# A change to a kernel

A Trainium2 kernel in raw Bass. Each change is traced through the code before it is run; then its result is given, and at the end why.

## The inputs

From the reference program:

~~~python
D_MODEL = 1024
BATCH = 1
SEQ = 512
DEPTH = 2
N_MIXERS = 2
N_A_LAYERS = (DEPTH + 1) // 2
N_B_LAYERS = DEPTH // 2
RMS_EPS = 1e-6
GLA_HEADS = 4
GLA_DK = D_MODEL // 2 // GLA_HEADS
GLA_DV = D_MODEL // GLA_HEADS
GLA_GATE_RANK = 16
GLA_TAU = 16.0
GLA_CHUNK = 64
GLA_IN = 2 * GLA_HEADS * GLA_DK + 2 * GLA_HEADS * GLA_DV + GLA_GATE_RANK
SWA_HEAD_DIM = 64
SWA_Q_HEADS = D_MODEL // SWA_HEAD_DIM
SWA_KV_HEADS = 2
SWA_GROUP = SWA_Q_HEADS // SWA_KV_HEADS
SWA_WINDOW = 128
SWA_BLOCK = 128
ROPE_THETA = 500000.0
ROPE_DIM = SWA_HEAD_DIM // 4
SWA_IN = (SWA_Q_HEADS + 2 * SWA_KV_HEADS) * SWA_HEAD_DIM
PEER_HEADS = 8
PEER_N_KEYS = 128
PEER_N_EXPERTS = PEER_N_KEYS * PEER_N_KEYS
PEER_QDIM = 128
PEER_HALF = PEER_QDIM // 2
PEER_TOPK = 16
PEER_TOKEN_BLOCK = 128
kernel_name = "hybrid_gla_swa_peer_trunk"
_drawn_inputs = setup_inputs
def setup_inputs(seed: int = 0) -> dict:
    key = jax.random.key(seed)
    ks = jax.random.split(key, 20)
    f32 = jnp.float32
    D = D_MODEL
    def w(k, shape, fan_in):
        return jax.random.normal(k, shape, f32) * (fan_in ** -0.5)
    def gain(k, shape):
        return 1.0 + 0.02 * jax.random.normal(k, shape, f32)
    return {
        "x": jax.random.normal(ks[0], (BATCH, SEQ, D), f32),
        "positions": jnp.broadcast_to(jnp.arange(SEQ, dtype=jnp.int32), (BATCH, SEQ)),
        "ln_mix": gain(ks[1], (DEPTH, D)),
        "ln_ffn": gain(ks[2], (DEPTH, D)),
        "gla_w_in": w(ks[3], (N_A_LAYERS, D, GLA_IN), D),
        "gla_w_alpha": w(ks[4], (N_A_LAYERS, GLA_GATE_RANK, GLA_HEADS * GLA_DK), GLA_GATE_RANK),
        "gla_b_alpha": 0.1 * jax.random.normal(ks[5], (N_A_LAYERS, GLA_HEADS * GLA_DK), f32),
        "gla_norm": gain(ks[6], (N_A_LAYERS, GLA_HEADS, GLA_DV)),
        "gla_w_out": w(ks[7], (N_A_LAYERS, GLA_HEADS * GLA_DV, D), GLA_HEADS * GLA_DV),
        "swa_w_in": w(ks[8], (N_B_LAYERS, D, SWA_IN), D),
        "swa_b_in": 0.02 * jax.random.normal(ks[9], (N_B_LAYERS, SWA_IN), f32),
        "swa_q_norm": gain(ks[10], (N_B_LAYERS, SWA_HEAD_DIM)),
        "swa_k_norm": gain(ks[11], (N_B_LAYERS, SWA_HEAD_DIM)),
        "swa_sinks": 0.5 * jax.random.normal(ks[12], (N_B_LAYERS, SWA_Q_HEADS), f32),
        "swa_w_out": w(ks[13], (N_B_LAYERS, SWA_Q_HEADS * SWA_HEAD_DIM, D), SWA_Q_HEADS * SWA_HEAD_DIM),
        "swa_b_out": 0.02 * jax.random.normal(ks[14], (N_B_LAYERS, D), f32),
        "peer_w_q": w(ks[15], (DEPTH, D, PEER_HEADS * PEER_QDIM), D),
        "peer_keys": w(ks[16], (DEPTH, PEER_HEADS, 2, PEER_N_KEYS, PEER_HALF), PEER_HALF),
        "peer_u": w(ks[17], (DEPTH, PEER_N_EXPERTS, D), D),
        "peer_v": w(ks[18], (DEPTH, PEER_N_EXPERTS, D), D),
    }
def setup_inputs(seed=0):
    import zlib
    import numpy as np
    out = dict(_drawn_inputs(seed))
    spreads = {}
    factors = {'ln_ffn': 8.0,
     'gla_norm': 5.104,
     'swa_b_in': 3.134,
     'swa_q_norm': 8.0,
     'swa_k_norm': 8.0,
     'swa_sinks': 148.375,
     'swa_b_out': 3.37,
     'peer_w_q': 3.1,
     'peer_keys': 3.089,
     'peer_u': 3.403,
     'peer_v': 3.084}
    for name, (base, spread) in spreads.items():
        noise = np.random.default_rng([zlib.crc32(name.encode()), seed]).standard_normal(out[name].shape)
        drawn = base * np.exp(spread * noise) if base else spread * noise
        out[name] = __import__('jax').numpy.asarray(drawn.astype(out[name].dtype))
    for name, factor in factors.items():
        out[name] = (out[name] * factor).astype(out[name].dtype)
    return out
~~~

## The kernel

This version passes the check below. Parts that the changes do not touch are left out, as marked.

~~~python
from contextlib import ExitStack
from itertools import chain
import numpy as np
import concourse.bass as bass
from concourse import mybir
F32 = mybir.dt.float32
U32 = mybir.dt.uint32
I32 = mybir.dt.int32
ALU = mybir.AluOpType
ACT = mybir.ActivationFunctionType
AX = mybir.AxisListType.X
P = 128
D = 1024
SEQ = 512
BLOCKS = SEQ // P
KT = D // P
EPS = 1e-6
HEADS_A, DK, DV, CHUNK, RANK, TAU = 4, 128, 256, 64, 16, 16.0
HEADS_Q, HEADS_KV, HD, WINDOW = 16, 2, 64, 128
GROUP = HEADS_Q // HEADS_KV
ROPE_HALF = HD // 4 // 2
THETA = 500000.0
HEADS_P, KEYS, HALF, TOPK = 8, 128, 64, 16
# ... lines 24 to 29 left out
SLOTS = 9
STAGES = 2 * BLOCKS
STRIP = 256
STRIPS = (20, 13)
RESIDENT = 9
CUTS = 2
CUT = 8 // CUTS
STREAMED = tuple(s - RESIDENT for s in STRIPS)
PARTS = 4
PART = HEADS_P // PARTS
# ... lines 40 to 42 left out
FREED = [[e for event in events for e in [None] * (CUTS - 1) + [event]] for events in DONE]
# ... lines 44 to 66 left out
TURN_OF = {n: turn for turn, n in enumerate(TURNED)}
# ... lines 68 to 121 left out
            "pick27": 17, "pick30": 21, "pick31": 21, "pick32": 21, "pick33": 23, "pick34": 23, "pick35": 26,
            "pick36": 29, "pick37": 29},
# ... lines 124 to 136 stand in the diff
    "act": [f"gexp{j}" for j in range(PARTS)],
    "dve": [f"{w}{j}" for j in range(PARTS) for w in ("seen", "gshift", "experts")],
}
ATTEND = {
    "pe": ["s0", "s1", "pT0", "s2", "o0", "pT1", "s3", "o1", "pT2", "o2", "pT3", "o3"],
    "act": ["p0", "p1", "pT0", "p2", "pT1", "p3", "pT2", "pT3"],
# ... lines 143 to 157 stand in the diff
    def __init__(self, kind, p):
        self.kind, self.p = kind, p
        self.layer = 0 if kind == "gla" else 1
        self.first = isinstance(p, int) and p == 0
    def value(self, engine, event):
        if event in CHOSEN[engine]:
# ... lines 164 to 171 left out
        before = 0 if self.layer == 0 else BLOCKS * per[0]
# ... lines 173 to 177 left out
class Steps:
    def __init__(self, eng, sem, passed):
        self.eng, self.sem, self.passed, self.n = eng, sem, passed, 0
    def restart(self):
        alone(self.eng, self.passed)
        self.eng.sem_clear(self.sem)
        self.n = 0
    def mark(self, ins):
        self.n += 1
        ins.then_inc(self.sem, 1)
    def settle(self):
        if self.n:
            self.eng.wait_ge(self.sem, self.n)
# ... lines 191 to 193 left out
def build(nc, x, positions, gain_mix, gain_ffn, strips0, strips1, w_lr, w_alpha, b_alpha, gla_gain,
# ... lines 195 to 197 left out
    h1 = nc.dram_tensor("h1", [SEQ, D], F32, kind="Internal").ap()
    with ExitStack() as ctx:
        def sb(name, shape, dt=F32):
            return ctx.enter_context(nc.sbuf_tensor(name, shape, dt))
        def sem(name):
            return ctx.enter_context(nc.semaphore(name))
# ... lines 204 to 215 left out
        xc = sb("xc", [P, D])
        actT = sb("actT", [P, KT, P])
        past = sb("past", [P, D])
        ident = sb("ident", [P, P])
# ... lines 220 to 227 left out
        ggla = sb("ggla", [P, KT])
# ... lines 229 to 234 left out
        mx = sb("mx", [P, 3, HEADS_Q])
        acc = ctx.enter_context(nc.psum_tensor("acc", [P, D], F32))
        ps = ctx.enter_context(nc.psum_tensor("ps", [P, 6, 512], F32))
        got = [sem(f"got{s}") for s in range(SLOTS)]
        used = [sem(f"used{s}") for s in range(SLOTS)]
        dotted = sem("dotted")
        gelued = sem("gelued")
        weighed = sem("weighed")
        diag_ready = sem("diag_ready")
        side_begun = sem("side_begun")
        side_folded = sem("side_folded")
        acc_taken = sem("acc_taken")
# ... lines 247 to 253 stand in the diff
        gain_loaded = sem("gain_loaded")
        small_loaded = sem("small_loaded")
        bias_loaded = sem("bias_loaded")
        res_loaded = [sem(f"res_loaded{i}") for i in range(RESIDENT)]
        slot_loaded = [sem(f"slot_loaded{c}") for c in range(CUTS)]
        ring_loaded = [sem(f"ring_loaded{i}") for i in range(SLOTS)]
        strip_used = sem("strip_used")
        consts_loaded = sem("consts_loaded")
        consts_late = sem("consts_late")
        keys_loaded = sem("keys_loaded")
        consts_made = sem("consts_made")
        consts_act = sem("consts_act")
        consts_dve = sem("consts_dve")
        N_CONST_LOADS, N_CONST_LATE = 3, 4
        N_CONST_MADE = 14
        def area(lo, *dims):
            n = int(np.prod(dims))
            v = arena[:, lo:lo + n]
            if len(dims) == 2:
                return v.rearrange("p (a b) -> p a b", a=dims[0])
            if len(dims) == 3:
                return v.rearrange("p (a b c) -> p a b c", a=dims[0], b=dims[1])
            return v
        y_sb = area(0, D)
        h_next = area(5 * D, D)
        hn = area(5 * D, KT, P)
# ... lines 280 to 286 stand in the diff
        g_enb = area(2560, HEADS_A, P)
        attnT = area(2560, HEADS_A, P)
        g_t = area(3072, HEADS_A, P)
        g_kft = area(3072, HEADS_A, DK)
        g_b = area(3584, HEADS_A, P)
        g_ef = area(4096, HEADS_A, P)
        g_qd = area(4608, HEADS_A, P)
# ... lines 294 to 300 stand in the diff
        invf = area(4760, ROPE_HALF)
        s_qk = area(0, HEADS_Q + HEADS_KV, HD)
# ... lines 303 to 308 left out
        s_o = area(4224, HEADS_Q, HD)
        bias_q = arena[0:1, 2048:2048 + D]
        bias_kv = arena[0:1, 4624:4624 + STRIP]
        bias_out = arena[0:1, 0:D]
        pqT = area(0, HEADS_P, P)
# ... lines 314 to 318 left out
        keysT = area(2048, HEADS_P, KEYS)
# ... lines 320 to 328 left out
        state0 = past[:, 0:D].rearrange("p (h v) -> p h v", h=HEADS_A)
        kT = past[:, 0:2 * 2 * P].rearrange("p (h t) -> p h t", h=HEADS_KV)
        vv = past[:, 4 * P:6 * P].rearrange("p (b n) -> p b n", b=2)
        def two_banks(a, b):
            return ps[:, a:b + 1, :].rearrange("p a n -> p (a n)")
        def said_by(eng, who, prep, event):
            eng.wait_ge((chosen if event in CHOSEN[who] else said)[who], prep.value(who, event))
# ... lines 336 to 349 left out
        def pq0(prep):
            return 16 if prep.layer == 0 else 9
        def released(eng, n):
            eng.wait_ge(used[n % SLOTS], n // SLOTS + 1)
        def began_by(eng, who, event):
            eng.wait_ge(chosen[who], HEAD_START[who].index(event) + 1)
# ... lines 356 to 382 left out
        def _(sp):
            def freed(prep, n):
                event = FREED[prep.layer][n]
                if event is None:
                    sp.wait_ge(strip_used, prep.strips_used(n))
                else:
                    said_by(sp, "pe", prep, event)
            def load_block(prep):
                src = x if prep.layer == 0 else h1
                stage = prep.p + BLOCKS * prep.layer
                if stage == 1:
                    sp.wait_ge(side_begun, 1)
                elif stage:
                    released(sp, pick_number(stage - 1, 0, VECTOR[kind_of(stage - 1)][0][0]))
                if prep.layer == 1:
                    sp.wait_ge(stored, prep.p * 16 + 17)
                sp.dma_start(xc[:], src[prep.p * P:(prep.p + 1) * P, :]).then_inc(x_loaded, 16)
                if prep.layer == 0:
                    if stage:
                        said_by(sp, "pe", before(prep), "scores3")
                    sp.dma_start(walpha, w_alpha).then_inc(small_loaded, 16)
                else:
                    said_by(sp, "pe", before(prep), "scores3")
                    sp.dma_start(bias_q, b_in[:, 0:D]).then_inc(small_loaded, 16)
                    sp.dma_start(bias_kv, b_in[:, D:D + STRIP]).then_inc(small_loaded, 16)
# ... lines 408 to 420 left out
            def load_streamed(prep):
                if prep.layer == 1:
                    said_by(sp, "pe", prep, "o3")
                    sp.dma_start(bias_out, b_out).then_inc(bias_loaded, 16)
                opening = prep.first and prep.layer == 0
                if opening:
                    for n in range(SLOTS):
                        sp.dma_start(ring[:, n, :], strips[0][RESIDENT + n]).then_inc(ring_loaded[n], 16)
# ... lines 429 to 434 stand in the diff
                        sp.dma_start(keysT, (keys0, keys1)[prep.layer]).then_inc(keys_loaded, 16)
                    for c in range(CUTS):
# ... lines 437 to 452 left out
            def close(s, layer):
                sp.wait_ge(acc_taken, s * 2 + 3)
                dst = h1 if layer == 0 else out
                sp.dma_start(dst[(s - layer * BLOCKS) * P:(s - layer * BLOCKS + 1) * P, :], y_sb).then_inc(stored, 16)
            load_block(Prep("gla", 0))
            for dst, src in ((gmix[:], gain_mix), (wlr[:], w_lr), (balpha[:], b_alpha)):
                sp.dma_start(dst, src).then_inc(consts_loaded, 16)
            for n in range(RESIDENT):
                load_kept(Prep("gla", 0), n)
            for dst, src in ((ggla[:], gla_gain),
                             (gqk[:].rearrange("p a d -> p (a d)"), qk_gain.to_broadcast([P, 2 * HD])),
                             (sink[:], sinks.to_broadcast([P, HEADS_Q])), (posi, positions)):
                sp.dma_start(dst, src).then_inc(consts_late, 16)
# ... lines 466 to 480 left out
            sp.wait_ge(stored, 16 * STAGES + 1)
        @block.gpsimd
        def _(pool):
            step = Steps(pool, own["pool"], passed["pool"])
            made = [0]
            def const(ins):
                made[0] += 1
                ins.then_inc(consts_made, 1)
                pool.wait_ge(consts_made, made[0])
# ... lines 490 to 543 left out
        def _(dve):
            step = Steps(dve, own["dve"], passed["dve"])
            def say(prep, event, ins):
                ins.then_inc(said["dve"], 1)
            def variance(prep, n, scale, event):
                v = stat[:, 1, 0:n]
                say(prep, event, dve.tensor_scalar(v, stat[:, 0, 0:n], scale, EPS, ALU.mult, ALU.add))
                said_by(dve, "dve", prep, event)
                return v
            def root(prep, n, v, sqrt_event):
                r, t, u = stat[:, 3, 0:n], stat[:, 4, 0:n], stat[:, 5, 0:n]
                said_by(dve, "act", prep, sqrt_event)
                step(dve.reciprocal(r, stat[:, 2, 0:n]))
                step(dve.tensor_tensor(t, r, r, ALU.mult))
                step(dve.tensor_tensor(u, t, v, ALU.mult))
                step(dve.tensor_scalar(t, u, -0.5, 1.5, ALU.mult, ALU.add))
                step(dve.tensor_tensor(v, r, t, ALU.mult))
                return v
            def normed(prep, at):
                yield at["var"]
                said_by(dve, "act", prep, "sq")
# ... lines 565 to 571 stand in the diff
                yield at["absx"]
                said_by(dve, "pe", prep, "alpha")
# ... lines 574 to 577 left out
                say(prep, "absx", dve.scalar_tensor_tensor(g_t, g_b, -1.0, g_b, ALU.mult, ALU.max))
# ... lines 579 to 585 left out
                say(prep, "bdiff", dve.tensor_tensor(
                    g_b.rearrange("p h (c t) -> p (h c) t", c=P // CHUNK),
                    chunks[:, :, CHUNK - 1:CHUNK].to_broadcast([P, HEADS_A * P // CHUNK, CHUNK]), chunks,
                    ALU.subtract))
# ... lines 590 to 594 left out
                say(prep, "qd", dve.tensor_tensor(g_kinv, k, g_enb, ALU.mult))
                said_by(dve, "dve", prep, "qd")
                step.settle()
                say(prep, "kf", dve.tensor_tensor(g_kf, k, g_ef, ALU.mult))
# ... lines 599 to 612 left out
                        step.mark(i)
                say(prep, "state0", i)
# ... lines 615 to 621 stand in the diff
                    if h < HEADS_A - 1:
# ... lines 623 to 640 stand in the diff
                step.restart()
                yield from normed(prep, at)
# ... lines 643 to 665 left out
                x1, x2 = s_qk[:, :, 0:ROPE_HALF], s_qk[:, :, ROPE_HALF:2 * ROPE_HALF]
# ... lines 667 to 677 left out
                say(prep, "qk", dve.tensor_copy(s_kdup[:, :, 1, :], kk))
# ... lines 679 to 707 left out
                oo = s_o.rearrange("p (g b a) d -> p g b a d", g=4, a=2)
                pp = two_banks(4, 5).rearrange("p (g b a d) -> p g b a d", g=4, b=2, a=2)
                for g in range(4):
# ... lines 711 to 720 stand in the diff
                yield at["x2"]
                said_by(dve, "pe", prep, "y")
# ... lines 723 to 730 left out
                yield at["var2"]
                said_by(dve, "act", prep, "sq2")
                v = variance(prep, 1, 1.0 / D, "var2")
# ... lines 734 to 740 stand in the diff
                    if prep.first and prep.layer == 0 and part == 0:
                        for step_of in choose(prep, {name: name for name in at}, part, heads[:1], True):
                            yield from step_of()
# ... lines 744 to 754 left out
            def choose(prep, at, part, heads, ahead=False):
                H = len(heads)
                hs = slice(heads[0], heads[-1] + 1)
                ks = slice(HEADS_P + heads[0], HEADS_P + heads[-1] + 1)
                vs = [half * HEADS_P + h for half in range(2) for h in heads]
                def both(lists):
                    return lists.rearrange("p (a h) k -> p a h k", a=2)
                def score(i):
                    h = heads[i % H] % PART
                    return ps[:, (4, 0)[part % 2] + i // H, h * KEYS:(h + 1) * KEYS]
# ... lines 765 to 771 stand in the diff
                        step.mark(dve.max(top[:, v, 0:8], score(i)))
                    yield at[f"pick{part}1"]
                    step.settle()
# ... lines 775 to 781 left out
                    else:
                        ins.then_inc(chosen["dve"], 1)
# ... lines 784 to 809 left out
                def pairs():
# ... lines 811 to 824 left out
                    ).then_inc(chosen["dve"], 1)
# ... lines 826 to 839 left out
                def experts():
# ... lines 841 to 867 left out
                    dve.tensor_copy(pick[:, cols], ef[:, 0, hs].rearrange("p h k -> p (h k)"))\
                       .then_inc(chosen["dve"], 1)
# ... lines 870 to 872 left out
            def take_h(s):
                dve.wait_ge(dotted, s * PICKS + 1)
                dve.tensor_copy(h_now[:], h_next).then_inc(h_taken, 1)
                dve.wait_ge(h_taken, s + 1)
                if isinstance(s, int) and s == 0:
                    dve.tensor_copy(side[:], xc[:]).then_inc(side_begun, 1)
                    dve.wait_ge(side_begun, 1)
            def serve(s, layer):
                vector = VECTOR[kind_of(s)]
                copied = kind_of(s) == "first"
                def add(r, i):
# ... lines 884 to 896 left out
                    dve.scalar_tensor_tensor(side[:], ring[:, slot, D:2 * D], coef[:, slot:slot + 1],
                                             (side if began else xc)[:], ALU.mult, ALU.add).then_inc(used[slot], 1)
                def part(r, picks):
# ... lines 900 to 937 left out
            dve.wait_ge(consts_made, N_CONST_MADE)
# ... lines 939 to 956 left out
        def _(act):
            step = Steps(act, own["act"], passed["act"])
            def say(ins):
                ins.then_inc(said["act"], 1)
# ... lines 961 to 978 stand in the diff
                if not (prep.first and prep.layer == 0):
                    said_by(act, "pe", before(prep), "scores3")
                say(act.activation(actT[:].rearrange("p k t -> p (k t)"), xc[:], ACT.Square,
# ... lines 982 to 986 left out
            def gla(prep, at):
# ... lines 988 to 1011 left out
                said_by(act, "pe", prep, "kfT")
                say(act.activation(g_kft, ps[:, 5, :].rearrange("p (h t) -> p h t", h=HEADS_A), ACT.Copy))
# ... lines 1014 to 1023 stand in the diff
                step.settle()
                say(i)
# ... lines 1026 to 1032 stand in the diff
                yield from normed(prep, at)
                yield at["qsq"]
# ... lines 1035 to 1052 left out
                def soften(g):
                    yield at[f"p{g}"]
                    said_by(act, "dve", prep, f"m{g}")
                    for j in range(4):
                        i = act.activation(s_p[g % 2][:, j], s_p[g % 2][:, j], ACT.Exp,
                                           bias=mx[:, 0, 4 * g + j:4 * g + j + 1],
# ... lines 1059 to 1063 left out
                def turn_out(g):
                    yield at[f"pT{g}"]
                    said_by(act, "pe", prep, f"pT{g}")
                    if g >= 2:
                        said_by(act, "pe", prep, f"o{g - 2}")
                    say(act.activation(s_pT[g % 2].rearrange("p k t -> p (k t)"), two_banks(2, 3), ACT.Copy))
# ... lines 1070 to 1076 left out
            def select(prep, at):
# ... lines 1078 to 1084 left out
                def turn_out(j):
                    yield at[f"ev{j}"]
                    said_by(act, "pe", prep, f"pq{j}")
# ... lines 1088 to 1095 stand in the diff
                    yield from turn_out(2)
                    yield from weigh(prep, at, 0)
                    yield from weigh(prep, at, 1)
                    yield from turn_out(3)
# ... lines 1100 to 1105 stand in the diff
                        yield from weigh(prep, at, j - 1)
                if PARTS - 1 < upto:
                    yield from weigh(prep, at, PARTS - 1)
            def weigh(prep, at, j):
# ... lines 1110 to 1114 left out
                act.activation(ef[:, 1, hs], ef[:, 0, hs], ACT.Exp).then_inc(chosen["act"], 1)
# ... lines 1116 to 1120 left out
            def serve(s, layer):
                tensor = TENSOR[kind_of(s)]
                def part(r, picks):
                    for i in picks:
# ... lines 1125 to 1130 left out
                        act.activation(coef[:, slot:slot + 1], gate[:, col:col + 1], ACT.Copy,
                                       scale=gelu[:, slot:slot + 1]).then_inc(weighed, 1)
# ... lines 1133 to 1135 left out
                        turn = TURN_OF[n]
                        if turn >= 4:
                            released(act, TURNED[turn - 4])
                        act.activation(diag[:, turn % 4, :], ident[:], ACT.Copy,
                                       scale=coef[:, slot:slot + 1]).then_inc(diag_ready, 1)
                return part
            def close(s, prep):
# ... lines 1143 to 1146 left out
                for b in range(2):
                    act.activation(y_sb[:, b * 512:(b + 1) * 512], acc[:, b * 512:(b + 1) * 512],
                                   ACT.Copy).then_inc(acc_taken, 1)
            def stage(s, layer, prep, pieces):
                beside(serve(s, layer), pieces)
# ... lines 1152 to 1157 stand in the diff
                    act.wait_ge(consts_dve, 1)
                    for dst, w in ((sinb, 1), (cosb, 2)):
# ... lines 1160 to 1172 left out
        def _(pe):
            def say(ins):
# ... lines 1175 to 1184 stand in the diff
                return weight(prep, n)
            def cut_loaded(prep, n, c):
                if in_ring(prep, n):
                    pe.wait_ge(ring_loaded[n - RESIDENT], 16)
                elif n >= RESIDENT:
                    pe.wait_ge(slot_loaded[c], prep.slot_uses(n - RESIDENT) * 16)
            def cut_done(n, c, ins):
                if n >= RESIDENT and c < CUTS - 1:
                    used_up(ins)
            def left(prep, n, bank, side):
# ... lines 1195 to 1200 stand in the diff
                return i
            def query(prep, j):
                n = pq0(prep) + j
# ... lines 1204 to 1222 stand in the diff
                        cut_done(n, k // CUT, i)
# ... lines 1224 to 1237 stand in the diff
                for k in range(KT):
                    i = pe.matmul(ps[0:RANK, 4, 0:P], wlr[:, k, :], actT[:, k, :], start=(k == 0), stop=(k == KT - 1))
# ... lines 1240 to 1258 left out
                say(i)
                said_by(pe, "dve", prep, "kf")
# ... lines 1261 to 1266 stand in the diff
                    if 8 + n >= RESIDENT and n < 3:
                        used_up(i)
                    if n == 2:
# ... lines 1270 to 1307 stand in the diff
                yield at["qT"]
                said_by(pe, "dve", prep, "qk")
# ... lines 1310 to 1344 left out
                                              start=(b == 0), stop=(b == 1))
                    say(i)
# ... lines 1347 to 1354 stand in the diff
                for b in range(2):
                    i = pe.matmul(ps[:, 2 + b, :], ones[0:1, :], ffn_gain[:, b * 512:(b + 1) * 512], start=True,
                                  stop=True)
                say(i)
            def select(prep, at):
# ... lines 1360 to 1382 stand in the diff
                    said_by(pe, "act", prep, f"pq{j}")
                    if j >= 2:
# ... lines 1385 to 1391 stand in the diff
                    say(i)
            def preps(prep):
                return (gla if prep.kind == "gla" else swa)(prep, AT[prep.kind]["pe"])
            def serve(s, layer):
                tensor = TENSOR[kind_of(s)]
                def part(r, picks):
                    if r == FOLD_AT and picks[0] == 0:
                        fold(s, VECTOR[kind_of(s)])
                    for i in picks:
# ... lines 1401 to 1403 left out
                        slot, turn = n % SLOTS, TURN_OF[n]
                        pe.wait_ge(diag_ready, turn + 1)
# ... lines 1406 to 1421 left out
            pe.wait_ge(consts_made, N_CONST_MADE)
# ... lines 1423 to 1476 left out
~~~

## The check

Each version is built for the chip and then run in the instruction-level simulator with its race detector on. The run must end, and the outputs must be finite and agree with the reference within bounds. A version can fail by a data race, a semaphore race, a deadlock, NaN or inf, wrong values, a read of memory that it has not written, or a refusal by the build. The simulator fills memory that was never written with NaN and refuses most reads of bytes that still belong to an earlier tile.

## Change 1, to the kernel above

~~~diff
--- before.py
+++ after.py
@@ -124,13 +124,13 @@
 }
 def opening(engine):
     return {name: LATE[engine].get(name, name) for name in AT["gla"][engine]}
-HEAD_START = {"pe": [], "act": ["gexp"], "dve": ["gshift", "experts"]}
+HEAD_START = {"pe": ["pq", "scores"], "act": ["pq", "gexp"], "dve": ["gshift", "experts"]}
 LOWEST = -3.0e38
 HIDDEN = -1e30
 SELECT = {
-    "pe": ["gain", "h2T"] + [f"{w}{j}" for j in range(PARTS) for w in ("pq", "scores")],
-    "act": ["sq2", "sqrt2", "h2T"] + [f"pq{j}" for j in range(PARTS)],
-    "dve": ["x2", "var2", "h2"],
+    "pe": ["gain", "h2T_a", "h2T"] + [f"{w}{j}" for j in range(PARTS) for w in ("pq", "scores")],
+    "act": ["sq2", "sqrt2", "h2T_a", "h2T"] + [f"pq{j}" for j in range(PARTS)],
+    "dve": ["x2", "var2", "h2_a", "h2"],
 }
 CHOSEN = {
     "pe": [],
@@ -143,15 +143,18 @@
 }
 EVENTS = {
     "gla": {
-        "pe": ["hT", "q", "lr", "k", "alpha", "v", "attn", "kfT", "upd", "r", "o", "oT", "y"] + SELECT["pe"],
-        "act": ["sq", "sqrt", "hT", "lr", "exp", "ln", "decay", "v", "kf", "silu", "osq", "osqrt", "oT"]
+        "pe": ["hT_a", "hT", "q", "lr", "k", "alpha", "v", "attn", "kfT", "upd", "r", "o", "upd1", "oT_a", "oT", "y"]
+              + SELECT["pe"],
+        "act": ["sq", "sqrt", "hT_a", "hT", "lr", "exp", "ln", "decay", "v", "kf", "silu", "osq", "osqrt", "oT_a", "oT"]
                + SELECT["act"],
-        "dve": ["var", "h", "absx", "bdiff", "qd", "kf", "attn", "state0", "state1", "ovar", "o"] + SELECT["dve"],
+        "dve": ["var", "h_a", "h", "absx", "bdiff", "qd", "kf", "attn", "state0", "ovar", "o_a", "o", "state1"]
+               + SELECT["dve"],
     },
     "swa": {
-        "pe": ["hT", "q", "kv", "qT"] + ATTEND["pe"] + ["oT", "y"] + SELECT["pe"],
-        "act": ["sq", "sqrt", "hT", "qsq", "qsqrt", "kprev", "qT"] + ATTEND["act"] + ["den", "oT"] + SELECT["act"],
-        "dve": ["var", "h", "qvar", "v", "qk"] + [f"m{g}" for g in range(4)] + ["o"] + SELECT["dve"],
+        "pe": ["hT_a", "hT", "q", "kv", "qT"] + ATTEND["pe"] + ["oT_a", "oT", "y"] + SELECT["pe"],
+        "act": ["sq", "sqrt", "hT_a", "hT", "qsq", "qsqrt", "kprev", "qT"] + ATTEND["act"] + ["den", "oT_a", "oT"]
+               + SELECT["act"],
+        "dve": ["var", "h_a", "h", "qvar", "v", "qk"] + [f"m{g}" for g in range(4)] + ["o_a", "o"] + SELECT["dve"],
     },
 }
 class Prep:
@@ -247,7 +250,7 @@
         stored = sem("stored")
         h_taken = sem("h_taken")
         said = {"pe": sem("pe_said"), "act": sem("act_said"), "dve": sem("dve_said")}
-        chosen = {"act": sem("act_chosen"), "dve": sem("dve_chosen")}
+        chosen = {"pe": sem("pe_chosen"), "act": sem("act_chosen"), "dve": sem("dve_chosen")}
         own = {"pe": sem("pe_step"), "act": sem("act_step"), "dve": sem("dve_step"), "pool": sem("pool_step")}
         passed = {e: sem(e + "_passed") for e in own}
         x_loaded = sem("x_loaded")
@@ -280,7 +283,7 @@
         junk = area(D, D)
         ffn_gain = arena[0:1, 5 * D:6 * D]
         g_v = area(0, HEADS_A, DV)
-        o_sq = area(0, HEADS_A, DV)
+        o_sq = area(4096, HEADS_A, DV)
         g_r = area(1024, HEADS_A, DV)
         walpha = arena[0:RANK, 2048:2560]
         g_eb = area(2048, HEADS_A, P)
@@ -294,7 +297,7 @@
         g_kinv = area(5120, HEADS_A, P)
         g_kf = area(5632, HEADS_A, P)
         state1 = area(5120, HEADS_A, DV)
-        g_o = area(5120, HEADS_A, DV)
+        g_o = area(4096, HEADS_A, DV)
         angle = area(4624, 4, BLOCKS, ROPE_HALF)
         posi = area(4752, BLOCKS).bitcast(I32)
         posf = area(4756, BLOCKS)
@@ -429,6 +432,8 @@
                 for n in range(STREAMED[prep.layer]):
                     if n == GAIN_AT[prep.layer]:
                         said_by(sp, "pe", prep, "oT")
+                        if prep.layer == 0:
+                            said_by(sp, "dve", prep, "state1")
                         sp.dma_start(ffn_gain, gain_ffn[prep.layer:prep.layer + 1, :]).then_inc(gain_loaded, 16)
                     if n == KEYS_AT[prep.layer]:
                         said_by(sp, "pe", prep, "y")
@@ -565,7 +570,10 @@
                 v = variance(prep, 1, 1.0 / D, "var")
                 yield at["h"]
                 r = root(prep, 1, v, "sqrt")
-                say(prep, "h", dve.tensor_scalar(hn.rearrange("p k t -> p (k t)"), xc[:], r, None, ALU.mult))
+                h = hn.rearrange("p k t -> p (k t)")
+                for b, event in enumerate(("h_a", "h")):
+                    half = slice(b * 512, (b + 1) * 512)
+                    say(prep, event, dve.tensor_scalar(h[:, half], xc[:, half], r, None, ALU.mult))
             def gla(prep, at):
                 step.restart()
                 yield from normed(prep, at)
@@ -615,7 +623,20 @@
                 said_by(dve, "dve", prep, "state0")
                 step.settle()
                 yield at["state1"]
-                said_by(dve, "pe", prep, "o")
+                said_by(dve, "act", prep, "osq")
+                v = variance(prep, HEADS_A, 1.0 / DV, "ovar")
+                yield at["o"]
+                r = root(prep, HEADS_A, v, "osqrt")
+                for h in range(HEADS_A):
+                    i = dve.scalar_tensor_tensor(g_o[:, h], two_banks(0, 1)[:, h * DV:(h + 1) * DV], r[:, h:h + 1],
+                                                 g_r[:, h], ALU.mult, ALU.mult)
+                    if h % 2 == 0:
+                        step.mark(i)
+                    else:
+                        step.settle()
+                        say(prep, ("o_a", "o")[h // 2], i)
+                said_by(dve, "dve", prep, "o")
+                said_by(dve, "pe", prep, "upd1")
                 for h in range(HEADS_A):
                     i = dve.scalar_tensor_tensor(state0[:, h], state1[:, h], last[:, h, 1, CHUNK - 1:CHUNK],
                                                  two_banks(4, 5)[:, h * DV:(h + 1) * DV], ALU.mult, ALU.add)
@@ -623,18 +644,6 @@
                         step.mark(i)
                 say(prep, "state1", i)
                 said_by(dve, "dve", prep, "state1")
-                step.settle()
-                said_by(dve, "act", prep, "osq")
-                v = variance(prep, HEADS_A, 1.0 / DV, "ovar")
-                yield at["o"]
-                r = root(prep, HEADS_A, v, "osqrt")
-                for h in range(HEADS_A):
-                    i = dve.scalar_tensor_tensor(g_o[:, h], two_banks(2, 3)[:, h * DV:(h + 1) * DV], r[:, h:h + 1],
-                                                 g_r[:, h], ALU.mult, ALU.mult)
-                    if h < HEADS_A - 1:
-                        step.mark(i)
-                say(prep, "o", i)
-                said_by(dve, "dve", prep, "o")
                 step.settle()
                 yield from select(prep, at)
             def swa(prep, at):
@@ -711,10 +720,11 @@
                     for par in range(2):
                         i = dve.tensor_tensor(oo[:, g, :, par, :], pp[:, g, :, par, :],
                                               rd[:, g, par].to_broadcast([P, 2, HD]), ALU.mult)
-                        if (g, par) != (3, 1):
+                        if (g, par) in ((1, 1), (3, 1)):
+                            step.settle()
+                            say(prep, ("o_a", "o")[g // 2], i)
+                        else:
                             step.mark(i)
-                step.settle()
-                say(prep, "o", i)
                 said_by(dve, "dve", prep, "o")
                 yield from select(prep, at)
             def select(prep, at):
@@ -734,7 +744,10 @@
                 yield at["h2"]
                 r = root(prep, 1, v, "sqrt2")
                 said_by(dve, "pe", prep, "gain")
-                say(prep, "h2", dve.scalar_tensor_tensor(h_next, xc[:], r, two_banks(2, 3), ALU.mult, ALU.mult))
+                for b, event in enumerate(("h2_a", "h2")):
+                    half = slice(b * 512, (b + 1) * 512)
+                    say(prep, event, dve.scalar_tensor_tensor(h_next[:, half], xc[:, half], r, ps[:, 2 + b, :], ALU.mult,
+                                                              ALU.mult))
                 said_by(dve, "dve", prep, "h2")
                 for part in range(PARTS):
                     heads = range(part * PART, (part + 1) * PART)
@@ -765,7 +778,10 @@
                 cols = bass.ds(prep.p * PICKS + heads[0] * TOPK, H * TOPK)
                 def highest():
                     yield at[f"pick{part}0"]
-                    said_by(dve, "pe", prep, f"scores{part}")
+                    if ahead:
+                        began_by(dve, "pe", "scores")
+                    else:
+                        said_by(dve, "pe", prep, f"scores{part}")
                     alone(dve, passed["dve"])
                     step.settle()
                     for i, v in enumerate(vs):
@@ -961,18 +977,21 @@
             def sqrt(prep, n, var_event):
                 said_by(act, "dve", prep, var_event)
                 say(act.activation(stat[:, 2, 0:n], stat[:, 1, 0:n], ACT.Sqrt))
-            def turned(prep, event, gain=None):
-                said_by(act, "pe", prep, event)
-                if gain is None:
-                    say(act.activation(actT[:].rearrange("p k t -> p (k t)"), two_banks(0, 1), ACT.Copy))
-                    return
-                for k in range(KT):
-                    src = ps[:, k // 4, (k % 4) * P:(k % 4 + 1) * P]
-                    i = act.activation(actT[:, k, :], src, ACT.Copy, scale=gain[:, k:k + 1])
-                    if k < KT - 1:
-                        step.mark(i)
-                step.settle()
-                say(i)
+            def turned(prep, event, gain=None, bank=0):
+                for b, part in enumerate((event + "_a", event)):
+                    said_by(act, "pe", prep, part)
+                    ks = range(b * CUT, (b + 1) * CUT)
+                    if gain is None:
+                        say(act.activation(actT[:, ks[0]:ks[-1] + 1, :].rearrange("p k t -> p (k t)"), ps[:, bank + b, :],
+                                           ACT.Copy))
+                        continue
+                    for k in ks:
+                        i = act.activation(actT[:, k, :], ps[:, bank + b, (k % CUT) * P:(k % CUT + 1) * P], ACT.Copy,
+                                           scale=gain[:, k:k + 1])
+                        if k < ks[-1]:
+                            step.mark(i)
+                    step.settle()
+                    say(i)
             def normed(prep, at):
                 yield at["sq"]
                 act.wait_ge(x_loaded, (prep.p + prep.layer * BLOCKS) * 16 + 16)
@@ -1014,10 +1033,12 @@
                 yield at["silu"]
                 said_by(act, "pe", prep, "r")
                 say(act.activation(g_r.rearrange("p h v -> p (h v)"), two_banks(2, 3), ACT.Silu))
+                if prep.first:
+                    act.activation(mx[:, 2, 0:1], ident[:, 0:1], ACT.Sqrt)
                 yield at["state1"]
                 said_by(act, "pe", prep, "o")
                 for h in range(HEADS_A):
-                    i = act.activation(o_sq[:, h], two_banks(2, 3)[:, h * DV:(h + 1) * DV], ACT.Square,
+                    i = act.activation(o_sq[:, h], two_banks(0, 1)[:, h * DV:(h + 1) * DV], ACT.Square,
                                        accum_out=stat[:, 0, h:h + 1])
                     if h < HEADS_A - 1:
                         step.mark(i)
@@ -1026,7 +1047,7 @@
                 yield at["osqrt"]
                 sqrt(prep, HEADS_A, "ovar")
                 yield at["oT"]
-                turned(prep, "oT", ggla)
+                turned(prep, "oT", ggla, 2)
                 yield from select(prep, at)
             def swa(prep, at):
                 step.restart()
@@ -1088,8 +1109,12 @@
                     say(act.activation(pqT[:, PART * j:PART * (j + 1), :], ps[:, 2:4, (j % 2) * P:(j % 2 + 1) * P],
                                        ACT.Copy))
                 upto = late_from(prep)[1]
-                yield from turn_out(0)
                 if prep.first and prep.layer == 0:
+                    yield at["ev0"]
+                    began_by(act, "pe", "pq")
+                    act.activation(pqT[:, 0, :], ps[:, 2, 0:P], ACT.Copy).then_inc(chosen["act"], 1)
+                    said_by(act, "pe", prep, "pq0")
+                    say(act.activation(pqT[:, 1, :], ps[:, 3, 0:P], ACT.Copy))
                     yield from turn_out(1)
                     began_by(act, "dve", "gshift")
                     act.activation(ef[:, 1, 0], ef[:, 0, 0], ACT.Exp).then_inc(chosen["act"], 1)
@@ -1100,6 +1125,7 @@
                     yield from weigh(prep, at, 2)
                     yield from weigh(prep, at, 3)
                     return
+                yield from turn_out(0)
                 for j in range(1, PARTS):
                     yield from turn_out(j)
                     if j - 1 < upto:
@@ -1152,6 +1178,8 @@
                 close(s, prep)
             act.sem_inc(acc_taken, 1)
             act.sem_inc(stored, 1)
+            act.wait_ge(consts_made, 2)
+            act.activation(mx[:, 2, 0:1], ident[:, 0:1], ACT.Sqrt)
             rest = gla(Prep("gla", 0), opening("act"))
             for piece in rest:
                 if piece == "ln":
@@ -1175,10 +1203,15 @@
                 ins.then_inc(said["pe"], 1)
             def used_up(ins):
                 ins.then_inc(strip_used, 1)
-            def turn(src):
+            def turn(src, bank=0, ready=None):
                 for k in range(KT):
-                    i = pe.transpose(ps[:, k // 4, (k % 4) * P:(k % 4 + 1) * P], src[:, k, :], ident[:])
-                say(i)
+                    if ready and k % CUT == 0:
+                        said_by(pe, "dve", ready[0], ready[1] + ("_a", "")[k // CUT])
+                    i = pe.transpose(ps[:, bank + k // 4, (k % 4) * P:(k % 4 + 1) * P], src[:, k, :], ident[:])
+                    if ready and k % CUT == CUT - 1:
+                        say(i)
+                if not ready:
+                    say(i)
             def strip(prep, n):
                 if n < RESIDENT and prep.first:
                     pe.wait_ge(res_loaded[n], 16 * (prep.layer + 1))
@@ -1195,6 +1228,8 @@
                 w = strip(prep, n)
                 for c in range(2):
                     for k in range(KT):
+                        if n == 0 and c == 0 and k % CUT == 0:
+                            said_by(pe, "act", prep, ("hT_a", "hT")[k // CUT])
                         i = pe.matmul(ps[:, bank, (2 * side + c) * P:(2 * side + c + 1) * P],
                                       w[:, k, c * P:(c + 1) * P], actT[:, k, :], start=(k == 0),
                                       stop=(k == KT - 1))
@@ -1204,19 +1239,43 @@
                 w = strip(prep, n)
                 for cut in range(CUTS):
                     cut_loaded(prep, n, cut)
+                    if j == 0:
+                        said_by(pe, "act", prep, ("h2T_a", "h2T")[cut])
                     for c in range(2):
-                        for k in range(cut * CUT, (cut + 1) * CUT):
-                            i = pe.matmul(ps[:, 2 + c, (j % 2) * P:(j % 2 + 1) * P], w[:, k, c * P:(c + 1) * P],
-                                          actT[:, k, :], start=(k == 0), stop=(k == KT - 1))
+                        i = query_part(w, j, c, cut)
                     cut_done(n, cut, i)
                 return i
-            def right(prep, n, dst, bias=None):
+            def query_part(w, j, c, cut):
+                for k in range(cut * CUT, (cut + 1) * CUT):
+                    i = pe.matmul(ps[:, 2 + c, (j % 2) * P:(j % 2 + 1) * P], w[:, k, c * P:(c + 1) * P],
+                                  actT[:, k, :], start=(k == 0), stop=(k == KT - 1))
+                return i
+            def first_head(prep):
+                w = strip(prep, pq0(prep))
+                for cut in range(CUTS):
+                    cut_loaded(prep, pq0(prep), cut)
+                    said_by(pe, "act", prep, ("h2T_a", "h2T")[cut])
+                    i = query_part(w, 0, 0, cut)
+                i.then_inc(chosen["pe"], 1)
+                pe.wait_ge(keys_loaded, 16)
+                began_by(pe, "act", "pq")
+                for half in range(2):
+                    rows = slice(half * HALF, (half + 1) * HALF)
+                    i = pe.matmul(ps[:, 4 + half, 0:KEYS], pqT[rows, 0, :], keysT[rows, 0, :], start=True, stop=True)
+                i.then_inc(chosen["pe"], 1)
+                for cut in range(CUTS):
+                    i = query_part(w, 0, 1, cut)
+                    cut_done(pq0(prep), cut, i)
+                return i
+            def right(prep, n, dst, bias=None, after=None):
                 w = strip(prep, n)
                 if bias is not None:
                     pe.matmul(dst, ones[0:1, :], bias, start=True, stop=False)
                 for k in range(KT):
                     if k % CUT == 0:
                         cut_loaded(prep, n, k // CUT)
+                        if after:
+                            said_by(pe, "act", prep, after + ("_a", "")[k // CUT])
                     i = pe.matmul(dst, actT[:, k, :], w[:, k, :], start=(k == 0 and bias is None),
                                   stop=(k == KT - 1))
                     if k % CUT == CUT - 1:
@@ -1224,14 +1283,12 @@
                 return i
             def normed(prep, at):
                 yield at["hT"]
-                said_by(pe, "dve", prep, "h")
                 if not (prep.first and prep.layer == 0):
                     said_by(pe, "dve", before(prep), "seen3")
-                turn(hn)
+                turn(hn, 0, (prep, "h"))
             def gla(prep, at):
                 yield from normed(prep, at)
                 yield at["q0"]
-                said_by(pe, "act", prep, "hT")
                 left(prep, 0, 2, 0)
                 yield at["q1"]
                 say(left(prep, 1, 2, 1))
@@ -1261,6 +1318,12 @@
                 for h in range(HEADS_A):
                     i = pe.transpose(ps[:, 5, h * P:(h + 1) * P], g_kf[:, h], ident[:])
                 say(i)
+                def update(c):
+                    rows = slice(c * CHUNK, (c + 1) * CHUNK)
+                    for h in range(HEADS_A):
+                        m = pe.matmul(two_banks(4 * c, 4 * c + 1)[:, h * DV:(h + 1) * DV],
+                                      g_kft[rows, h, :], g_v[rows, h, :], start=True, stop=True)
+                    say(m)
                 for n in range(4):
                     yield at[f"r{n}"]
                     i = right(prep, 8 + n, two_banks(2, 3)[:, n * STRIP:(n + 1) * STRIP])
@@ -1270,38 +1333,32 @@
                         yield at["upd"]
                         said_by(pe, "act", prep, "kf")
                         said_by(pe, "dve", prep, "attn")
-                        for c in range(2):
-                            rows = slice(c * CHUNK, (c + 1) * CHUNK)
-                            for h in range(HEADS_A):
-                                m = pe.matmul(two_banks(4 * c, 4 * c + 1)[:, h * DV:(h + 1) * DV],
-                                              g_kft[rows, h, :], g_v[rows, h, :], start=True, stop=True)
-                        say(m)
+                        update(0)
                 say(i)
                 for h in range(HEADS_A):
                     if h % 2 == 0:
                         yield at[f"o{h // 2}"]
-                        said_by(pe, "act", prep, "silu")
                         said_by(pe, "dve", prep, "state0")
-                    o = two_banks(2, 3)[:, h * DV:(h + 1) * DV]
+                    o = two_banks(0, 1)[:, h * DV:(h + 1) * DV]
                     pe.matmul(o, attnT[:, h], g_v[:, h], start=True, stop=True)
-                    pe.matmul(o[0:CHUNK], g_qd[:, h, 0:CHUNK], state0[:, h], start=False, stop=True,
-                              skip_group_check=True)
+                    if not prep.first:
+                        pe.matmul(o[0:CHUNK], g_qd[:, h, 0:CHUNK], state0[:, h], start=False, stop=True,
+                                  skip_group_check=True)
                     i = pe.matmul(o[CHUNK:P], g_qd[:, h, CHUNK:P], state1[:, h], start=False, stop=True,
                                   skip_group_check=True)
                 say(i)
+                update(1)
                 yield at["oT"]
-                said_by(pe, "dve", prep, "o")
-                turn(g_o.rearrange("p h (a t) -> p (h a) t", t=P))
+                turn(g_o.rearrange("p h (a t) -> p (h a) t", t=P), 2, (prep, "o"))
                 yield from select(prep, at)
             def swa(prep, at):
                 yield from normed(prep, at)
                 for n in range(4):
                     yield at[f"q{n}"]
                     if n == 0:
-                        said_by(pe, "act", prep, "hT")
                         pe.wait_ge(small_loaded, BLOCKS * 16 + (prep.p + 1) * 32)
                     i = right(prep, n, two_banks(0, 1)[:, n * STRIP:(n + 1) * STRIP],
-                              bias_q[:, n * STRIP:(n + 1) * STRIP])
+                              bias_q[:, n * STRIP:(n + 1) * STRIP], None if n else "hT")
                 say(i)
                 yield at["kv"]
                 say(right(prep, 4, ps[:, 2, 0:STRIP], bias_kv))
@@ -1347,8 +1404,7 @@
                 for event in ATTEND["pe"]:
                     yield from {"s": score, "pT": turn_p, "o": weigh}[event[:-1]](int(event[-1]))
                 yield at["oT"]
-                said_by(pe, "dve", prep, "o")
-                turn(s_o.rearrange("p (k a) d -> p k (a d)", a=2))
+                turn(s_o.rearrange("p (k a) d -> p k (a d)", a=2), 0, (prep, "o"))
                 yield from select(prep, at)
             def spread_gain(prep):
                 pe.wait_ge(gain_loaded, (prep.p + prep.layer * BLOCKS) * 16 + 16)
@@ -1360,23 +1416,22 @@
                 n0 = out0(prep)
                 for n in range(4):
                     yield at[f"out{n}"]
-                    said_by(pe, "act", prep, "oT")
+                    if n == 0 and prep.layer == 0:
+                        said_by(pe, "dve", prep, "state1")
                     bias = bias_out[:, n * STRIP:(n + 1) * STRIP] if prep.layer else None
                     if prep.layer and n == 0:
                         pe.wait_ge(bias_loaded, prep.p * 16 + 16)
-                    i = right(prep, n0 + n, two_banks(4, 5)[:, n * STRIP:(n + 1) * STRIP], bias)
+                    i = right(prep, n0 + n, two_banks(4, 5)[:, n * STRIP:(n + 1) * STRIP], bias, None if n else "oT")
                     if n0 + n >= RESIDENT and n < 3:
                         used_up(i)
                 say(i)
                 spread_gain(prep)
                 yield at["h2T"]
-                said_by(pe, "dve", prep, "h2")
-                turn(h_next.rearrange("p (k t) -> p k t", k=KT))
+                turn(h_next.rearrange("p (k t) -> p k t", k=KT), 0, (prep, "h2"))
                 for j in range(PARTS):
                     yield at[f"pq{j}"]
-                    if j == 0:
-                        said_by(pe, "act", prep, "h2T")
-                    say(query(prep, j))
+                    ahead = prep.first and prep.layer == 0 and j == 0
+                    say(first_head(prep) if ahead else query(prep, j))
                     yield at[f"sc{j}"]
                     if j == 0:
                         pe.wait_ge(keys_loaded, (prep.p + prep.layer * BLOCKS) * 16 + 16)
@@ -1385,7 +1440,7 @@
                         said_by(pe, "dve", prep, f"seen{j - 2}")
                     for half in range(2):
                         rows = slice(half * HALF, (half + 1) * HALF)
-                        for h in range(PART):
+                        for h in range(1 if ahead else 0, PART):
                             i = pe.matmul(ps[:, (4, 0)[j % 2] + half, h * KEYS:(h + 1) * KEYS],
                                           pqT[rows, PART * j + h, :], keysT[rows, PART * j + h, :], start=True,
                                           stop=True)
~~~

### Trace

1. Hunks in order.
- `HEAD_START`: pe gains "pq", "scores"; act gains "pq". `SELECT`, `EVENTS`: "_a" halves, "upd1", dve "state1" moved last.
- `chosen["pe"]` added.
- `o_sq` 0→4096, `g_o` 5120→4096.
- sp: `ffn_gain` load also waits dve "state1" in layer 0.
- dve: "h", gla "o", swa "o", "h2" in halves; gla "o" reads banks 0-1; state step moved last; `highest` waits `began_by` when ahead.
- act: `turned` in halves with `bank`; two unsignalled Sqrt writes to `mx[:, 2, 0:1]`; "osq" reads banks 0-1; "oT" reads banks 2-3; `pqT` heads 0 and 1 copied singly.
- pe: `turn`, `left`, `query`, `right` wait per half; `first_head` (banks 2-5); `update(1)` after "o"; o in banks 0-1; "silu" wait removed; "state1" wait in `select`.

2. Event counts. pe after "kfT" says upd, r, o, upd1, oT_a, oT, y, gain, h2T_a, h2T, pq0, scores0. dve says state0, ovar, o_a, o, state1. act `turned` says twice; the opening branch says "pq0" once. All match the lists. `chosen["pe"]` reaches 1 and 2 for `began_by` "pq" and "scores". `chosen["act"]` gains one increment and "gexp" now waits for 2. The `CHOSEN` offset in `Prep.value` is left out.

3. Arena. `g_o` and `o_sq` span 4096-5119, covering `g_ef` and `g_qd` (4608-5119). act writes `o_sq` after `said_by(act, "pe", prep, "o")`, the last matmul reading `g_qd`; `g_ef` was read by "kf" long before. `g_o` follows `said_by(dve, "act", prep, "osq")`. `g_v` (0-1023), read late by `update(1)`, is no longer overwritten by `o_sq`. `state1` (5120-6143) shares bytes with `ffn_gain`; the new sp wait covers that load.

4. Banks 0-1 for o. `update(0)` writes them, the dve "state0" step follows (its lines are left out), and the o matmuls wait `said_by(pe, "dve", prep, "state0")`. act reads after pe "o". dve reads after "osq" and "osqrt", so the two readers never share the bank. The next pe write, `turn(h_next..., 0, ...)`, waits dve "h2_a", after `said_by(dve, "dve", prep, "o")`. Each head's `start=True` matmul covers 128 partitions and sets its columns' bits, so the `start=False` matmuls add; heads run in sequence. For the first block the `state0` matmul is dropped; the zeroing of `state0` is left out.

5. Banks 2-3 and the removed "silu" wait. Is Silu's read of banks 2-3 over before the oT transposes? They wait dve "o_a", which follows act "osqrt". "osq" was awaited with value above that of "silu", and act says count completions, so Silu is done. The same chain covers dve's read of `g_r`. `spread_gain` writes banks 2-3 after `right(..., "oT")` waited act "oT_a" and "oT".

6. Banks 4-5. `update(1)` now writes them after pe "o". Bank 5's reader, the `g_kft` copy, is behind `said_by(pe, "act", prep, "kf")`. dve reads after "upd1"; `select` overwrites only after dve "state1". The write of `state0` needs its reader, the o matmul, done: dve waited "osq", which follows pe "o".

7. Halves. `CUT` = 4. k = 0-3 transposes `hn` columns 0-511 into bank 0 after "h_a"; k = 4-7 into bank 1 after "h". act reads bank 0 while pe writes bank 1: different banks. For gla o, heads 0-1 are k = 0-3. At h = 1, `step.settle()` waits for h = 0 before the say is attached. For swa, g = 0, 1 are heads 0-7, k = 0-3. `left` waits only at n = 0, c = 0; the wait blocks the sequencer, so later matmuls are covered. act's write of `actT` k = 4-7 and pe's read of k = 0-3 are disjoint.

8. `first_head` up to "pq0". Bank 2 is written after act "h2T_a", behind dve "h2_a", the reader of bank 2. Bank 3 comes after "h2T". act copies `ps[:, 2, 0:P]` after `chosen["pe"]` = 1; pe waits `began_by(pe, "act", "pq")` before going on, and next writes banks 4, 5, 3. `pqT[:, 0]` overlays `bias`/`g_v` bytes whose readers finished before "y". `keys_loaded` 16 needs only pe "y". `cut_done` fires once, as in `query`. act copies bank 3 after "pq0" and says "pq0" before pe runs `query(prep, 1)`, since `said_by(pe, "act", prep, "pq0")` stands between. No wait cycle appears.

9. Head 0 and head 1 scores. `first_head` writes `ps[:, 4 + half, 0:KEYS]` and raises `chosen["pe"]` to 2. dve `choose(..., heads[:1], True)` has H = 1, so `score(0)` = `ps[:, 4, 0:128]` and `score(1)` = `ps[:, 5, 0:128]`. It reads them with `dve.max` after `began_by(dve, "pe", "scores")`, and again at `pick01`. pe meanwhile runs c = 1 (8 matmuls), says "pq0", waits `keys_loaded` and act "pq0", then for j = 0, h = 1 writes `ps[:, 4 + half, 128:256]`. Does anything order these writes with dve's reads? The printed waits are `said_by(pe, "act", prep, f"pq{j}")` and, only `if j >= 2`, dve "seen". act's "pq0" say follows only pe waits; `began_by(act, "dve", "gshift")` comes after `turn_out(1)`. Before the change dve waited `scores0`, which covered both heads. Now the pe write and dve read fall in banks 4-5, all 128 partitions, unordered. The columns are disjoint, but the Trainium skill, "PSUM — Partial Sum Buffer", states that two engines on one bank × quadrant collide even on disjoint columns. This is a bank conflict, and the timings overlap closely.

10. Sqrt into `mx[:, 2, 0:1]`. The first waits `consts_made` ≥ 2; which constant makes `ident` is left out. Neither carries an increment. The second write, at "silu" of block 0, follows many act says, and act later waits on events derived from them, for example pe "r". The Trainium skill, "PSUM — Partial Sum Buffer", gives ScalarE's queue as strict FIFO, which is issue order; later says such as "osq" come from instructions behind it. Other uses of `mx[:, 2]` are left out and belong to swa, far later. This is a weaker candidate of the same class. Operands are SBUF fp32, inputs 0 or 1, legal.

11. Same-engine neighbours on dve. "h_a" and "h" write disjoint halves and read `r` settled by `step`. `variance` "ovar" waits on itself. The state step follows `said_by(dve, "dve", prep, "o")`, and the trailing `step.settle()` remains.

12. Weighing. Counts, arena moves and per-half waits close. The unordered pe write and dve read in banks 4-5 of step 9 exist on every schedule in the first block's `select`; the unsignalled `mx` writes rank second. A pass would need the check to follow bytes only, since the columns are disjoint and the values unaffected. The forecast is a data race by PSUM bank conflict.

Verdict before the run: it fails with a data race (chance of passing: 40 in 100).

### Result

The version failed with a data race.

~~~text
PsumBankConflict: PSUM bank conflict (core 0): PE WRITE(ps) and the earlier DVE READ(ps) both use PSUM bank 6, partitions 0-31, and nothing orders them: the earlier instruction is DVE instruction #78 and engine PE is only synchronized with DVE instructions through #74.
Prior Instruction I-5773 : DVE MatchReplace out=[dt.float32@arena_set+1024:[[6144, 128], [1, 128]]] in=[dt.float32@arena_set+3072:[[6144, 128], [1, 8]], dt.float32@ps_set+2048:[[3072, 128], [1, 128]]] imm_value=-3e+38  update:S[dve_step]++1
Current Instruction I-19475 :  PE Matmult wait:S[act_said]>=20 out=[dt.float32@ps_set+2176:[[3072, 128], [1, 128]]] in=[dt.float32@arena_set+2176:[[6144, 64], [1, 128]], dt.float32@arena_set+128:[[6144, 64], [1, 128]]] start_tensor_calc=True stop_tensor_calc=True tile_size=(64, 128) tile_position=(0, 0) 
~~~

## Trying a fix

Step 9 found it: bank 6 is `ps[:, 4]` behind two `acc` banks; 2176 is head 1's PE write, 2048 head 0's DVE read, and `act_said` 20 is "pq0". Similarly, `right` issues its bias matmul into bank 0 of `ps` before waiting for act "hT_a".

~~~diff
--- before.py
+++ after.py
@@ -1270,4 +1270,6 @@
             def right(prep, n, dst, bias=None, after=None):
                 w = strip(prep, n)
+                if after:
+                    said_by(pe, "act", prep, after + "_a")
                 if bias is not None:
                     pe.matmul(dst, ones[0:1, :], bias, start=True, stop=False)
@@ -1439,4 +1441,6 @@
                     if j >= 2:
                         said_by(pe, "dve", prep, f"seen{j - 2}")
+                    if ahead:
+                        began_by(pe, "dve", "gshift")
                     for half in range(2):
                         rows = slice(half * HALF, (half + 1) * HALF)
~~~

"gshift" follows all reads of head 0's scores, so PE writes head 1 after them. DVE reaches "gshift" from the early "scores" alone, likely without needing head 1, so no cycle is expected. In `right`, the bias matmul now follows act's read of bank 0. No increment or count changes. The risk left is layer 1 and later blocks, which the first run may not have reached, and left-out waits in `pairs`. Chance of passing: 80 in 100.

The patched version passed the check.

The pass, in the simulator and not on a chip, bears out step 9. Waiting for "gshift" cures the fault but gives up overlapping head 1's scores with VectorE's work on head 0 up to that event, which may come later than VectorE's last read of the bank; waiting for `scores0` in `highest` would lose the early start. That "gshift" follows all reads is a guess at left-out lines. The `right` hunk, not tested alone, is unproven: waits in pieces served at `yield at["q0"]` may already give that order.

## Why change 1 failed

The rule that decides is in the Trainium skill, "PSUM — Partial Sum Buffer": two engines on one bank × quadrant collide even on disjoint columns. On the chip, accesses that overlap in time give status 1004 and mostly wrong reads. In the kernel before change 1, `said_by(dve, "pe", prep, f"scores{part}")` held VectorE's reads until both heads were written.

The trace in hindsight. Step 9 decided it. The message names the MatchReplace read, which step 9 covered only through `dve.max` and `pick01`; its own line is left out.



Step 7 misplaces the wait of `step.settle()` at h = 1: it is issued after head 1's instruction, which carries the say, so it does not hold the say back. It also passes over the bias matmul in `right`, which stands ahead of the half's wait. Steps 2, 4 and 10 rested on left-out lines.

Step 12's doubt is settled: in PSUM the check also compares bank and partitions between two engines, so disjoint columns do not clear an unordered pair from two engines. The second candidate, the unsignalled Sqrt writes to `mx[:, 2, 0:1]`, stands unchanged in the patched version; the simulator raises nothing there, and the chip was not run.

To carry over. When a change lets VectorE or ScalarE start on the first part of a PSUM result early, list every later TensorE write into the same bank and quadrant, disjoint columns included, and find the wait that orders each one after those reads.
